# A change to a kernel

A Trainium2 kernel in raw Bass. Each change is traced through the code before it is run; then its result is given, and at the end why.

## The inputs

From the reference program:

~~~python
D_MODEL = 1024
BATCH = 1
SEQ = 128
DEPTH = 2
DEC_BATCH = 1
DEC_SEQ = 512
PAST_LEN = 128
GRID_W = 64
HEAD_DIM = 64
N_Q_HEADS = 8
N_KV_HEADS = 2
Q_PER_KV = N_Q_HEADS // N_KV_HEADS
ATTN_W = N_Q_HEADS * HEAD_DIM
KV_W = N_KV_HEADS * HEAD_DIM
WINDOW = 128
BLOCK = 128
ATTN_SCALE = 0.125
ROPE_THETA = 10000.0
NEG = -1e30
RWKV_HEADS = 4
RWKV_W = RWKV_HEADS * HEAD_DIM
DECAY_RANK = 64
ICLR_RANK = 64
GATE_RANK = 128
SHIFT_WIDTH = 3
DECAY_SCALE = 0.6065306597126334
GN_EPS = 64e-5
RWKV_IN_W = 3 * RWKV_W + GATE_RANK + 2 * DECAY_RANK + 2 * ICLR_RANK
RWKV_SPLITS = (RWKV_W, 2 * RWKV_W, 3 * RWKV_W, 3 * RWKV_W + GATE_RANK,
               3 * RWKV_W + GATE_RANK + 2 * DECAY_RANK)
FNET_GROUPS = 4
FNET_W = FNET_GROUPS * HEAD_DIM
MIX_W = ATTN_W + RWKV_W + FNET_W
IN_W = ATTN_W + 2 * KV_W + RWKV_IN_W + FNET_W
IN_SPLITS = (ATTN_W, ATTN_W + KV_W, ATTN_W + 2 * KV_W, ATTN_W + 2 * KV_W + RWKV_IN_W)
D_FF = -(-8 * D_MODEL // (3 * 256)) * 256
RMS_EPS = 1e-6
~~~

The reference program's inputs, by name, type and shape:

~~~text
x_prompt: float32 [1, 128, 1024]
x_sample: float32 [1, 512, 1024]
cache_k: float32 [1, 2, 128, 2, 64]
cache_v: float32 [1, 2, 128, 2, 64]
state_rwkv: float32 [1, 2, 2, 4, 64, 64]
c: float32 [1, 1024]
c_ctx: float32 [1024]
w_ada: float32 [2, 1024, 6144]
b_ada: float32 [2, 6144]
norm_mix_g: float32 [2, 1024]
norm_ffn_g: float32 [2, 1024]
w_in: float32 [2, 1024, 2176]
w_out: float32 [2, 1024, 1024]
attn_sink: float32 [2, 8]
rwkv_shift_w: float32 [2, 3, 1152]
rwkv_w0: float32 [2, 2, 256]
rwkv_w_up: float32 [2, 2, 64, 256]
rwkv_a0: float32 [2, 2, 256]
rwkv_a_up: float32 [2, 2, 64, 256]
rwkv_g_up: float32 [2, 128, 256]
rwkv_k_k: float32 [2, 256]
rwkv_k_a: float32 [2, 256]
rwkv_r_k: float32 [2, 4, 64]
rwkv_ln_g: float32 [2, 256]
rwkv_ln_b: float32 [2, 256]
ffn_w_in: float32 [2, 1024, 5632]
ffn_w_out: float32 [2, 2816, 1024]
norm_final_g: float32 [1024]
~~~

## The kernel

This version passes the check below. Parts that the changes do not touch are left out, as marked.

~~~python
import math
import numpy as np
import concourse.bass as bass
from concourse import mybir
from contextlib import ExitStack
D = 1024
NC_ = 128
NL = 512
T = NL + NC_
DEPTH = 2
KT = D // 128
DFF = 2816
# ... lines 13 to 15 left out
CH = 64
NCH = T // CH
LCH = NL // CH
DECAY = 0.6065306597126334
# ... lines 20 to 52 left out
    for i, (kind, _) in enumerate(CHUNKS):
# ... lines 54 to 72 left out
LAST_UNIT = {x[1]: n for n, x in enumerate(UNITS)}
def item_order():
    o = [("norm", 0), ("small", 0)]
    o += [("rw", m) for m in range(9)]
    o += [("q", 0), ("q", 1), ("swap", 0), ("q", 2), ("swap", 1), ("q", 3), ("swap", 2),
# ... lines 78 to 90 stand in the diff
        for i in range(FH * hf, FH * hf + FH):
            o += [("gate", i), ("up", i)]
        o += [("f2", m, hf) for m in range(KT)]
    return o
ATT_A = (0, 1)
ATT_B = (2, 3, 4)
ITEMS = item_order()
ITEM_AT = {x: i for i, x in enumerate(ITEMS)}
NITEM = len(ITEMS)
assert NITEM % 2 == 0 and len(ITEM_AT) == NITEM
def key_tiles(b):
    if b == 4:
        return [("lat", 4)]
    near = [("lat", t) for t in (b - 1, b, b + 1) if 0 <= t <= 3]
    return [("cache", 0)] + near if b == 3 else near + [("cache", 0)]
def key_runs(b):
    near = [t for kind, t in key_tiles(b) if kind == "lat"]
    runs = [("lat", near[0], len(near))]
# ... lines 109 to 114 stand in the diff
    return {0: (256, 640), 3: (0, 384)}.get(b, (128, 640))
GROUPS = [[(0, 0, 0), (1, 0, 1), (2, 1, 3), (3, 1, 2)],
          [(0, 0, 2), (1, 0, 3), (2, 1, 1), (3, 1, 0)],
          [(0, 0, 4), (2, 1, 4)]]
# ... lines 119 to 151 left out
class Signal:
    def __init__(self, sem, per_layer, primed=0):
        self.sem, self.per, self.made, self.primed = sem, per_layer, 0, primed
# ... lines 155 to 157 left out
    def upto(self, l, n):
        assert n + self.primed > 0
        return l * self.per + n + self.primed
    def check(self, name, extra=0):
        if self.made - extra != DEPTH * self.per:
            print("SIGNAL", name, "makes", self.made - extra, "in all, declared per layer", self.per)
        return self.made - extra == DEPTH * self.per
class Own:
    def __init__(self, eng, sem, per_layer):
        self.eng, self.sem, self.per, self.n, self.l, self.most = eng, sem, per_layer, 0, 0, 0
    def after(self, ins):
        self.n += 1
# ... lines 170 to 176 stand in the diff
    ALU = mybir.AluOpType
    ACT = mybir.ActivationFunctionType
    AX = mybir.AxisListType
    MUL, ADD, SUB, MAX = ALU.mult, ALU.add, ALU.subtract, ALU.max
    ctx = ExitStack()
    with ctx:
        def sb(name, shape):
            return ctx.enter_context(nc.sbuf_tensor(name, shape, f32))
        signals = {}
        def sig(name, per, primed=0):
            s = Signal(ctx.enter_context(nc.semaphore(name)), per, primed)
            signals[name] = s
            return s
        def sem(name):
            return ctx.enter_context(nc.semaphore(name))
# ... lines 192 to 199 left out
        attmask = sb("attmask", [128, 640])
        mats = sb("mats", [128, 5, 128])
        reset = sb("reset", [128, T])
        lora = sb("lora", [128, 3, 256])
        prow = sb("prow", [NPR, 128])
        par = sb("par", [128, NPR])
        cvec = sb("cvec", [128, 24])
        csil = sb("csil", [128, KT, 32])
        pick = sb("pick", [128, 2])
        csil_s = sb("csil_s", [128, 16])
# ... lines 210 to 215 stand in the diff
        end = sb("end", [128, 2, NCH])
# ... lines 217 to 225 stand in the diff
        s0in = sb("s0in", [128, 2, 128])
        with nc.sbuf_tensor("h", [128, KT, T], f32) as h, nc.sbuf_tensor("mix", [128, 25736], f32) as mix:
            pass
        def sbr(name, shape):
            return ctx.enter_context(nc.sbuf_tensor(name, shape, f32r))
        with ExitStack() as part:
            def sbp(name, shape):
                return part.enter_context(nc.sbuf_tensor(name, shape, f32r))
# ... lines 234 to 245 left out
        ident, swapm, onesD, ones64, mean64 = (mats[:, i, :] for i in range(5))
# ... lines 247 to 251 left out
        qt = rows(5760, 4)
        kt = mixv(8320, T)
        vtok = mixv(8960, T)
        uf = rows(9600, 2)
        S2 = rows(S2_AT, 2)
        CC = rows(12160, 2)
# ... lines 258 to 262 left out
        PB = 16006
# ... lines 264 to 271 left out
        UG = [mix[:, b + 1536:b + 1792].rearrange("p (h a t) -> p h a t", h=2, a=2) for b in pb]
        Qt = [mix[:, b + 1792:b + 1920].rearrange("p (c t) -> p c t", c=2) for b in pb]
        tA, tK, tB, tV = range(4)
        KA, KR, BA, BR = range(4)
        def a_and_w1(p, r, hd):
            at = pb[p] + 64 * hd
            return mix[r, at:at + 1280].rearrange("p (a t) -> p a t", t=640)[:, :, 0:64]
        def b_and_br(p, r, hd):
            at, step = pb[p] + 256 + 64 * hd, 704 + 192 * hd
# ... lines 281 to 288 stand in the diff
        yout = mix[:, 0:2 * D].rearrange("p (a t) -> p a t", a=2)
        PS = ctx.enter_context(nc.psum_tensor("PS", [128, 8, 512], f32))
        ps = [PS[:, i, :] for i in range(8)]
        ld_const = sem("ld_const")
# ... lines 293 to 295 left out
        ld_par = sig("ld_par", 16 * 6)
# ... lines 297 to 303 left out
        acc_ready = sig("acc_ready", NITEM)
        acc_free = [sig(f"acc_free{i}", NITEM // 2, primed=1) for i in range(2)]
# ... lines 306 to 318 left out
        rot_done = sig("rot_done", 5, primed=1)
# ... lines 320 to 322 left out
        kk_sq = sig("kk_sq", 2)
        rk_prod = sig("rk_prod", 2)
        cum_ready = sig("cum_ready", 2)
        exps_ready = sig("exps_ready", 2)
# ... lines 327 to 339 stand in the diff
        n2 = 2 * NPAIR
        s0_ps = sig("s0_ps", 4, primed=1)
        s0_sb = sig("s0_sb", 4)
        tok_ps, tok_sb = sig("tok_ps", n2), sig("tok_sb", n2)
# ... lines 344 to 362 left out
        def taken(e, l, name):
            i = ITEM_AT[name]
            e.wait_ge(acc_free[i % 2].sem, acc_free[i % 2].upto(l, i // 2 + 1))
# ... lines 366 to 378 left out
        def _(e):
# ... lines 380 to 386 left out
            for l in range(DEPTH):
                e.wait_ge(par_ready.sem, par_ready.upto(l, 0))
                def prm(at, n, src):
                    e.dma_start(prow[at:at + n, :], src.rearrange("(a p) -> a p", p=128)).then_inc(ld_prow(16), 16)
# ... lines 391 to 403 left out
                for n, (kind, i) in enumerate(CHUNKS):
# ... lines 405 to 422 left out
                    done = w_ready[sl]
                    def src(w, c0, n_):
# ... lines 425 to 435 left out
                    elif kind in ("k", "v", "fn"):
                        c0 = {"k": 512, "v": 640, "fn": 1920 + 128 * i}[kind]
# ... lines 438 to 445 left out
                    elif kind == "wo":
                        wo = I["w_out"]
                        c0 = 256 * i
# ... lines 449 to 471 left out
        def _(e):
            own = Own(e, pool_own, POOL_CHAIN)
# ... lines 474 to 483 left out
            for l in range(DEPTH):
# ... lines 485 to 505 left out
                def prep(t):
                    e.wait_ge(conv_out.sem, conv_out.upto(l, 9))
                    e.wait_ge(acc_ready.sem, acc_ready.upto(l, ITEM_AT[("w", t, 0)] + 1))
                    nc.gpsimd.tensor_scalar(KK, ush[:, 2 + t, :], par[:, PR_KK + t:PR_KK + t + 1], None,
                                            MUL).then_inc(kk_raw(), 1)
                    own.after(nc.gpsimd.tensor_tensor(e01[:, 1, :], ush[:, t, :], ush[:, 2 + t, :], MUL))
                    nc.gpsimd.tensor_scalar(e01[:, 1, :], e01[:, 1, :], par[:, PR_RK + t:PR_RK + t + 1], None,
                                            MUL).then_inc(rk_prod(), 1)
                    e.wait_ge(s0_ps.sem, s0_ps.upto(l, 2 * t))
                    for d in range(2):
                        for g in range(2):
                            e.dma_start(s0in[0:64, d, 64 * g:64 * g + 64],
                                        I["state_rwkv"][0, l, d, 2 * t + g]).then_inc(ld_state[t](16), 16)
                    e.wait_ge(exps_ready.sem, exps_ready.upto(l, t + 1))
                    e.wait_ge(kk_ready.sem, kk_ready.upto(l, t + 1))
                    rb = ush[:, t:t + 1, :].to_broadcast([128, 2, T])
                    kb = KK.unsqueeze(1).to_broadcast([128, 2, T])
                    nc.gpsimd.tensor_tensor(h[:, 2:4, :], h[:, 2:4, :], rb, MUL)
                    nc.gpsimd.tensor_tensor(h[:, 0:2, :], h[:, 0:2, :], kb, MUL).then_inc(ar_done(), 1)
# ... lines 525 to 538 left out
        def _(e):
            mm = nc.tensor.matmul
            tr = nc.tensor.transpose
# ... lines 542 to 555 left out
            for l in range(DEPTH):
                def begin(name):
                    i, lat, cx = acc_item(name)
                    e.wait_ge(acc_free[i % 2].sem, acc_free[i % 2].upto(l, i // 2))
                    return lat, cx
# ... lines 561 to 573 left out
                def ada_rows(j):
# ... lines 575 to 577 left out
                    for i in (2 * j, 2 * j + 1):
                        w = chunk(("ada", i))[:, 0:2048].rearrange("p (k c) -> p k c", k=KT)
                        at = 256 * (i % 2)
# ... lines 581 to 676 left out
                tr(cx[:, 128:256], kt[:, NL:T], ident).then_inc(acc_ready(), 1)
                lat, cx = begin(("ckT", 0))
                e.wait_ge(ld_par.sem, ld_par.upto(l, ld_par.per))
                tr(lat[:, 0:128], ckv[:, 0, :], ident).then_inc(acc_ready(), 1)
                whole(UNIT_OF[("fn", 1)])
                def prep(t):
                    if t == 0:
                        e.wait_ge(lora_in.sem, lora_in.upto(l, 1))
                    for kind, which, src in (("w", 0, 7), ("a", 1, 8)):
                        for d in range(2):
                            lat, cx = begin((kind, t, d))
                            both(lat, cx, lora[64 * d:64 * d + 64, which, 128 * t:128 * t + 128], 0, 1,
                                 ush[64 * d:64 * d + 64, src, :]).then_inc(acc_ready(), 1)
                    lat, cx = begin(("kk", t))
                    e.wait_ge(kk_sq.sem, kk_sq.upto(l, t + 1))
                    both(lat, cx, ones64, 0, 1, e01[:, 0, :]).then_inc(acc_ready(), 1)
                    lat, cx = begin(("bonus", t))
                    e.wait_ge(rk_prod.sem, rk_prod.upto(l, t + 1))
                    both(lat, cx, ones64, 0, 1, e01[:, 1, :]).then_inc(acc_ready(), 1)
# ... lines 696 to 699 left out
                for t in range(5):
# ... lines 701 to 704 left out
                    last.then_inc(acc_ready(), 1)
                tc_, ts_ = chunk(("dftc", 0)), chunk(("dfts", 0))
                for f in range(2):
                    lat, cx = begin(("ft2", f))
                    if f == 0:
                        taken(e, l, ("ft1", 3))
                        taken(e, l, ("ft1", 4))
                    for t in range(4):
                        mm(lat[:, :], Z[:, t, 256 * f:256 * f + 128], tc_[:, 512 * t:512 * t + 512],
                           start=(t == 0), stop=False)
                        mm(lat[:, :], Z[:, t, 256 * f + 128:256 * f + 256], ts_[:, 512 * t:512 * t + 512],
                           start=False, stop=(t == 3))
# ... lines 717 to 775 stand in the diff
                        e.wait_ge(acc_free[q_].sem, acc_free[q_].upto(l, (items_before + 1 - q_) // 2))
                    e.wait_ge(o_sb.sem, o_sb.upto(l, blocks_before))
                    e.wait_ge(scaled_ready.sem, scaled_ready.upto(l, ht + 1))
                    e.wait_ge(ar_done.sem, ar_done.upto(l, ht + 1))
                    e.wait_ge(ld_state[ht].sem, ld_state[ht].upto(l, 64))
                    rows_of = (slice(0, 64), slice(64, 128))
                    for d in range(2):
                        tr(ps[7][:, 64 * d:64 * d + 64], s0in[0:64, d, :], ident[0:64, 0:64]).then_inc(s0_ps(), 1)
                    for g, group in enumerate(GROUPS):
# ... lines 785 to 787 left out
                        for n, (p, d, t) in enumerate(group):
# ... lines 789 to 798 left out
                            tr(b1[:, 384:512], ush[:, 4 + ht, c], ident).then_inc(tok_ps(), 1)
                        for n, (p, d, t) in enumerate(group):
                            e.wait_ge(tok_sb.sem, tok_sb.upto(l, base + n + 1))
                            tiles = [(hd, rows_of[hd], ck, rows_of[ck], slice(128 * t + 64 * ck, 128 * t + 64 * ck + 64))
# ... lines 803 to 826 left out
                        for lv in range(1, 6):
                            at = 5 * base + (lv - 1) * ng
# ... lines 829 to 834 left out
                            for n, (p, d, t) in enumerate(group):
                                e.wait_ge(p1_sb.sem, p1_sb.upto(l, at + n + 1))
# ... lines 837 to 896 left out
                    e.wait_ge(y_sb.sem, y_sb.upto(l, pair_index(ht, 2, 2)))
                    for d in range(2):
                        last = tr(ps[6][0:64, 128 * d:128 * d + 128], St[:, d, 0, :], ident)
                    last.then_inc(fin_ps(), 1)
# ... lines 901 to 907 stand in the diff
                    both(lat, cx, mean64, 0, 1, ush[:, 2 + t, :]).then_inc(acc_ready(), 1)
                for t in range(2):
                    lat, cx = begin(("var", t))
                    e.wait_ge(ysq_ready.sem, ysq_ready.upto(l, t + 1))
                    both(lat, cx, mean64, 0, 1, e01[:, t, :]).then_inc(acc_ready(), 1)
                for t in range(2):
                    lat, cx = begin(("g", t))
                    both(lat, cx, lora[:, 2, 128 * t:128 * t + 128], 0, 1, ush[:, 6, :]).then_inc(acc_ready(), 1)
                taken(e, l, ("ft2", 0))
                taken(e, l, ("ft2", 1))
                e.wait_ge(o_sb.sem, o_sb.upto(l, 5))
                src_of = {0: qt[:, 0, :], 1: qt[:, 1, :], 2: qt[:, 2, :], 3: qt[:, 3, :],
                          4: ush[:, 2, :], 5: ush[:, 3, :], 6: uf[:, 0, :], 7: uf[:, 1, :]}
                def out(m, ks, first):
# ... lines 922 to 925 left out
                    if first + len(ks) == KT:
                        last.then_inc(acc_ready(), 1)
# ... lines 928 to 942 left out
            for k in range(KT):
                e.wait_ge(sq_ready.sem, sq_ready.upto(DEPTH, k + 1))
                mm(lat[:, :], onesD, S2[:, k % 2, 0:NL], start=(k == 0), stop=(k == KT - 1))
                mm(cx[:, 0:NC_], onesD, S2[:, k % 2, NL:T], start=(k == 0), stop=(k == KT - 1)).then_inc(
                    sq_used.sem if k < KT - 1 else acc_ready.sem, 1)
# ... lines 948 to 958 left out
        def _(e):
# ... lines 960 to 962 left out
            act(cvec[:, :], ps[6][:, 0:24], ACT.Copy).then_inc(c_ready, 1)
# ... lines 964 to 983 left out
            def norm_shift(l, which):
                dst = h_hi if which else in_hi
                for k in range(KT):
                    e.wait_ge(h_scaled.sem, h_scaled.upto(l, which * KT + k + 1))
                    for s, (a, b) in enumerate(STREAMS):
                        last = act(dst[:, k, a:b], h[:, k, a:b], ACT.Identity,
                                   bias=mod[:, 24 * which + k, s:s + 1])
                    last.then_inc(h_ready(), 1)
            e.wait_ge(xT_sb, 10)
            for l in range(DEPTH):
                def ready(name):
                    i, lat, cx = acc_item(name)
                    e.wait_ge(acc_ready.sem, acc_ready.upto(l, i + 1))
                    return acc_free[i % 2], lat, cx
# ... lines 998 to 1000 left out
                free, lat, cx = ready(("small", 0))
# ... lines 1002 to 1014 left out
                def ada_rows(j):
                    e.wait_ge(ada_done.sem, ada_done.upto(l, 2 * j + 2))
                    e.wait_ge(mcol_ps.sem, mcol_ps.upto(l, j))
                    act(mrow[:, :], ps[6 + j % 2][:, :], ACT.Copy).then_inc(mrow_sb(), 1)
                for m in range(9):
                    weight_high(m + 2)
                    free, lat, cx = ready(("rw", m))
# ... lines 1022 to 1028 left out
                    act(ush[:, m, TH:T], cx[:, 0:TH], ACT.Copy, scale=w1).then_inc(free(), 1)
                    if m % 2 == 1 or m == 8:
                        ada_rows(4 + m // 2)
                for r, name in enumerate((("q", 0), ("q", 1), ("q", 2), ("q", 3), ("k", 0))):
                    weight_high(UNIT_OF[name] + 2)
                    free, lat, cx = ready(name)
# ... lines 1035 to 1038 left out
                    else:
                        e.wait_ge(rot_cos.sem, rot_cos.upto(l, r - 1))
                        e.wait_ge(acc_ready.sem, acc_ready.upto(l, ITEM_AT[("swap", r - 2)] + 1))
                    act(raw[:, r % 2, 0:TH], lat[:, 0:TH], ACT.Copy, scale=sc)
                    act(raw[:, r % 2, TH:NL], cx[:, 0:NL - TH], ACT.Copy, scale=sc).then_inc(rot_raw(), 1)
                    act(dst, cx[:, NL - TH:TH], ACT.Copy, scale=sc).then_inc(free(), 1)
# ... lines 1045 to 1047 left out
                free, lat, cx = ready(("v", 0))
                act(KK[:, 0:TH], lat[:, 0:TH], ACT.Copy)
                act(KK[:, TH:T], cx[:, 0:TH], ACT.Copy).then_inc(free(), 1)
                ada_rows(11)
                def fcopy(f):
                    free, lat, cx = ready(("fn", f))
                    act(uf[:, f, 0:TH], lat[:, 0:TH], ACT.Copy)
                    act(uf[:, f, TH:T], cx[:, 0:TH], ACT.Copy).then_inc(free(), 1)
                fcopy(0)
                free, lat, cx = ready(("kvT", 0))
                act(vtok[:, 0:NL], lat[:, :], ACT.Copy)
                act(vtok[:, NL:T], cx[:, 0:128], ACT.Copy)
                act(kvout[:, :], cx[:, 128:256], ACT.Copy).then_inc(free(), 1)
                free, lat, cx = ready(("ckT", 0))
                act(kcT[:, :], lat[:, 0:128], ACT.Copy).then_inc(free(), 1)
# ... lines 1063 to 1066 left out
                def prep(t):
                    for kind, slot0 in (("w", None), ("a", 6)):
                        for d in range(2):
                            free, lat, cx = ready((kind, t, d))
                            bias = par[:, (PR_W0 if kind == "w" else PR_A0) + 2 * d + t:
                                       (PR_W0 if kind == "w" else PR_A0) + 2 * d + t + 1]
                            dst = S2[:, d, :] if kind == "w" else h[:, 6 + d, :]
                            act(dst[:, 0:NL], lat[:, :], ACT.Sigmoid, bias=bias)
                            act(dst[:, NL:T], cx[:, 0:NC_], ACT.Sigmoid, bias=bias).then_inc(free(), 1)
                    e.wait_ge(kk_raw.sem, kk_raw.upto(l, t + 1))
                    act(e01[:, 0, :], KK, ACT.Square).then_inc(kk_sq(), 1)
                    free, lat, cx = ready(("kk", t))
                    act(e01[:, 0, 0:NL], lat[:, :], ACT.Sqrt, bias=eps[:, 1:2])
                    act(e01[:, 0, NL:T], cx[:, 0:NC_], ACT.Sqrt, bias=eps[:, 1:2]).then_inc(free(), 1)
# ... lines 1081 to 1093 stand in the diff
                    act(Z[:, t, :], lat[:, :], ACT.Copy).then_inc(free(), 1)
                for f in range(2):
# ... lines 1096 to 1146 stand in the diff
                        ck = 0 if d == 0 else LCH - 1
                        act(St[:, d, 0, :], ps[7][:, 64 * d:64 * d + 64], ACT.Copy,
                            scale=emid[:, d, ck:ck + 1]).then_inc(s0_sb(), 1)
                    for g, group in enumerate(GROUPS):
                        base = pair_index(ht, g, 0)
                        ng = len(group)
                        for n, (p, d, t) in enumerate(group):
                            e.wait_ge(tok_ps.sem, tok_ps.upto(l, base + n + 1))
                            act(TOK[p].rearrange("p (b a) t -> p b (a t)", b=2), PS[:, 2 * p:2 * p + 2, 256:512],
                                ACT.Copy).then_inc(tok_sb(), 1)
                        for lv in range(6):
                            for n, (p, d, t) in enumerate(group):
                                e.wait_ge(xy_ps.sem, xy_ps.upto(l, 6 * base + lv * ng + n + 1))
                                act(XY[p].rearrange("p a t -> p (a t)"), ps[2 * p + 1][:, 0:256],
                                    ACT.Copy).then_inc(xy_sb(), 1)
                        for n, (p, d, t) in enumerate(group):
                            e.wait_ge(ug_ps.sem, ug_ps.upto(l, base + n + 1))
                            act(UG[p].rearrange("p h a t -> p (h a t)"), ps[2 * p][:, 0:256],
                                ACT.Copy).then_inc(ug_sb(), 1)
                    e.wait_ge(fin_ps.sem, fin_ps.upto(l, ht + 1))
                    if ht == 1:
                        e.wait_ge(fin_st.sem, fin_st.upto(l, 64))
# ... lines 1169 to 1175 stand in the diff
                    act(e01[:, t, :], ush[:, 2 + t, :], ACT.Square).then_inc(ysq_ready(), 1)
                for t in range(2):
                    free, lat, cx = ready(("var", t))
                    act(e01[:, t, 0:NL], lat[:, :], ACT.Sqrt, bias=eps[:, 2:3])
                    act(e01[:, t, NL:T], cx[:, 0:NC_], ACT.Sqrt, bias=eps[:, 2:3]).then_inc(free(), 1)
# ... lines 1181 to 1187 left out
                for u in range(NPROJ + 2, NUNIT + 2):
# ... lines 1189 to 1191 left out
                    if name[0] == "gate":
                        i = name[1]
                        i_, lat, cx = acc_item(name)
                        e.wait_ge(acc_ready.sem, acc_ready.upto(l, i_ + 1))
# ... lines 1196 to 1200 left out
            for k in range(KT):
                if k >= 2:
                    e.wait_ge(sq_used.sem, sq_used.upto(DEPTH, k - 1))
                act(S2[:, k % 2, :], x[:, k, :], ACT.Square).then_inc(sq_ready.sem, 1)
            e.wait_ge(acc_ready.sem, acc_ready.upto(DEPTH, 1))
            act(rot[:, 0:NL], ps[0][:, :], ACT.Sqrt, bias=eps[:, 0:1])
            act(rot[:, NL:T], ps[2][:, 0:NC_], ACT.Sqrt, bias=eps[:, 0:1]).then_inc(acc_free[0].sem, 1)
# ... lines 1208 to 1216 left out
        def _(e):
            own = Own(e, dve_own, DVE_CHAIN)
            V = nc.vector
            for s in signals.values():
                if s.primed:
                    e.sem_inc(s.sem, s.primed)
            e.wait_ge(c_ready, 2)
            e.wait_ge(mn_zero, 4)
            V.tensor_reduce(pick[:, :], ident.rearrange("p (j s) -> p s j", j=4)[:, 0:2, :], AX.X, ADD).then_inc(c_ready, 1)
# ... lines 1226 to 1229 left out
            def gains(l, which):
                g = par[:, (PR_NMIX, PR_NFFN)[which]:(PR_NMIX, PR_NFFN)[which] + 8].unsqueeze(2).to_broadcast([128, 8, 2])
                V.scalar_tensor_tensor(gain[:, which, :, :], mod[:, 24 * which + 8:24 * which + 16, :], 1.0, g,
                                       ADD, MUL).then_inc(gain_ready(), 1)
# ... lines 1234 to 1253 left out
            for l in range(DEPTH):
                own.l, own.n = l, 0
                def ready(name):
                    i, lat, cx = acc_item(name)
                    e.wait_ge(acc_ready.sem, acc_ready.upto(l, i + 1))
                    return acc_free[i % 2], lat, cx
# ... lines 1260 to 1282 left out
                for r in range(5):
                    free, lat, cx = ready(("swap", r))
                    dst = qt[:, r, 0:NL] if r < 4 else kt[:, 0:NL]
                    e.wait_ge(rot_done.sem, rot_done.upto(l, r))
                    V.tensor_tensor(rot[:, 0:NL], lat[:, :], rope[:, 1, :], MUL).then_inc(free(), 1)
                    taken(e, l, ("swap", r))
                    e.wait_ge(rot_cos.sem, rot_cos.upto(l, r + 1))
                    V.tensor_tensor(dst, dst, rot[:, 0:NL], ADD).then_inc(rot_done(), 1)
# ... lines 1291 to 1296 left out
                def prep(t, step):
                    c0 = CC[:, 0, :].rearrange("p (c t) -> p c t", t=CH)
                    c1 = CC[:, 1, :].rearrange("p (c t) -> p c t", t=CH)
# ... lines 1300 to 1317 left out
                    elif step == 4:
                        own.after(V.tensor_tensor(end[:, :, :], end[:, :, :], mid[:, :, :], SUB))
                        V.tensor_tensor(S2, CC, S2, SUB).then_inc(cum_ready(), 1)
# ... lines 1321 to 1328 left out
                    elif step == 8:
                        e.wait_ge(exps_ready.sem, exps_ready.upto(l, t + 1))
# ... lines 1331 to 1340 left out
                    elif step == 11:
                        own.after(V.tensor_tensor(h[:, 6:8, :], h[:, 6:8, :], h[:, 4:6, :], MUL))
                    elif step == 12:
                        own.after(V.tensor_tensor(h[:, 4:6, :], h[:, 4:6, :], CC, MUL))
                    elif step == 13:
                        own.after(V.scalar_tensor_tensor(h[:, 6:8, :], h[:, 6:8, :], -1.0,
                                                         KK.unsqueeze(1).to_broadcast([128, 2, T]), MUL, MUL))
                    elif step == 14:
                        e.wait_ge(ar_done.sem, ar_done.upto(l, t + 1))
# ... lines 1350 to 1382 stand in the diff
                        base = pair_index(ht, g, 0)
                        ng = len(group)
                        for n, (p, d, t) in enumerate(group):
                            e.wait_ge(prod_ps.sem, prod_ps.upto(l, base + n + 1))
                            V.tensor_tensor(P1[p], PS[:, 2 * p:2 * p + 2, 256:320],
                                            lvl[:, d, 0:1, :].to_broadcast([128, 2, 64]), MUL).then_inc(l0_sb(), 1)
                            V.tensor_tensor(LP[p].rearrange("p h (a b) t -> p h a (b t)", a=2),
                                            PS[:, 2 * p:2 * p + 2, 0:256].rearrange("p h (a t) -> p h a t", a=2),
                                            masks[:, d, :].unsqueeze(1).unsqueeze(1).to_broadcast([128, 2, 2, 128]),
                                            MUL).then_inc(lp_sb(), 1)
                            e.wait_ge(l0_sb.sem, l0_sb.upto(l, base + n + 1))
                            V.tensor_tensor(T0[p], P1[p], eye64[:, :].unsqueeze(1).to_broadcast([128, 2, 64]),
                                            ADD).then_inc(t0_sb(), 1)
                        for lv in range(1, 6):
                            at = 5 * base + (lv - 1) * ng
                            for n, (p, d, t) in enumerate(group):
                                e.wait_ge(p1_ps.sem, p1_ps.upto(l, at + n + 1))
# ... lines 1400 to 1416 left out
                        for i, (p, d, t, hf, ck) in enumerate(steps):
                            if needs_state(ck, d):
# ... lines 1419 to 1421 left out
                                V.scalar_tensor_tensor(St[:, d, 1 - slot, :], ps[2 * p + 1 - hf][:, 256:320],
                                                       dec[:, d, ck:ck + 1], MN[:, p, 1, hf, :], MUL,
                                                       ADD).then_inc(st_sb(), 1)
# ... lines 1425 to 1430 left out
                            c = slice(128 * t, 128 * t + 128)
# ... lines 1432 to 1435 left out
                            else:
                                e.wait_ge(y_sb.sem, y_sb.upto(l, base + n))
                                V.tensor_tensor(yc, yc, yp, ADD).then_inc(y_sb(), 1)
                        if g == 1:
# ... lines 1440 to 1446 stand in the diff
                    free, lat, cx = ready(("mean", t))
                    y = ush[:, 2 + t, :]
                    V.tensor_tensor(y[:, 0:NL], y[:, 0:NL], lat[:, :], SUB)
                    V.tensor_tensor(y[:, NL:T], y[:, NL:T], cx[:, 0:NC_], SUB).then_inc(free(), 1)
                for t in range(2):
                    y = ush[:, 2 + t, :]
                    taken(e, l, ("var", t))
                    own.after(V.reciprocal(e01[:, t, :], e01[:, t, :]))
# ... lines 1455 to 1458 left out
                    free, lat, cx = ready(("g", t))
                    V.tensor_tensor(y[:, 0:NL], y[:, 0:NL], lat[:, :], MUL)
                    V.tensor_tensor(y[:, NL:T], y[:, NL:T], cx[:, 0:NC_], MUL).then_inc(free(), 1)
                def residual(name, m, gate_at, split):
                    free, lat, cx = ready(name)
# ... lines 1464 to 1468 left out
                    last.then_inc(free(), 1)
# ... lines 1470 to 1472 left out
                for hf in range(2):
                    for i in range(FH * hf, FH * hf + FH):
# ... lines 1475 to 1479 left out
                        free, lat, cx = ready(("up", i))
                        V.tensor_tensor(tmp[:, 0:TH], tmp[:, 0:TH], lat[:, 0:TH], MUL)
                        V.tensor_tensor(tmp[:, TH:T], tmp[:, TH:T], cx[:, 0:TH], MUL).then_inc(free(), 1)
# ... lines 1483 to 1556 left out
    arrays, I, O = {}, {}, {}
# ... lines 1558 to 1560 left out
        I[name] = nc.dram_tensor("in_" + name, a.shape, f32, kind="ExternalInput").ap()
# ... lines 1562 to 1566 left out
~~~

## The check

Each version is built for the chip and then run in the instruction-level simulator with its race detector on. The run must end, and the outputs must be finite and agree with the reference within bounds. A version can fail by a data race, a semaphore race, a deadlock, NaN or inf, wrong values, a read of memory that it has not written, or a refusal by the build. The simulator fills memory that was never written with NaN and refuses most reads of bytes that still belong to an earlier tile.

## Change 1, to the kernel above

~~~diff
--- before.py
+++ after.py
@@ -78,13 +78,8 @@
           ("k", 0), ("swap", 3), ("v", 0), ("swap", 4), ("fn", 0), ("kvT", 0), ("ckT", 0), ("fn", 1)]
     def prep(t):
         return [("w", t, 0), ("w", t, 1), ("a", t, 0), ("a", t, 1), ("kk", t), ("bonus", t)]
-    def attn(blocks):
-        r = []
-        for b in blocks:
-            r += [("s", b, i) for i in range(8)]
-        return r
-    o += prep(0) + [("ft1", i) for i in range(5)] + [("ft2", 0), ("ft2", 1)] + attn(ATT_A)
-    o += prep(1) + attn(ATT_B)
+    o += prep(0) + [("ft1", i) for i in range(5)] + [("ft2", 0), ("ft2", 1)]
+    o += prep(1)
     o += [("mean", 0), ("mean", 1), ("var", 0), ("var", 1), ("g", 0), ("g", 1)]
     o += [("out", m) for m in range(KT)] + [("norm", 1)]
     for hf in range(2):
@@ -109,6 +104,10 @@
     if b < 4:
         runs.insert(0 if b == 3 else 1, ("cache", 0, 1))
     return runs
+ATT = [(b, j) for b in ATT_A + ATT_B for j in range(4)]
+NATT_A = 4 * len(ATT_A)
+NATT = len(ATT)
+PV_AT = 3
 def mask_cols(b):
     if b == 4:
         return 0, 128
@@ -170,7 +169,7 @@
         ins.then_inc(self.sem, 1)
         self.most = max(self.most, self.n)
         self.eng.wait_ge(self.sem, self.l * self.per + self.n)
-DVE_CHAIN, POOL_CHAIN = 153, 2
+DVE_CHAIN, POOL_CHAIN = 93, 2
 def build(nc, I, O):
     f32 = mybir.dt.float32
     f32r = mybir.dt.float32r
@@ -210,6 +209,7 @@
         mod = sb("mod", [128, 48, 2])
         gain = sb("gain", [128, 3, KT, 2])
         sink = sb("sink", [128, 8])
+        nsink = sb("nsink", [128, 8])
         omka = sb("omka", [128, 2])
         eps = sb("eps", [128, 3])
         mid = sb("mid", [128, 2, NCH])
@@ -217,9 +217,8 @@
         emid = sb("emid", [128, 2, NCH])
         eend = sb("eend", [128, 2, NCH])
         dec = sb("dec", [128, 2, NCH])
-        negm = sb("negm", [128, 2, 8])
-        den = sb("den", [128, 2, 8])
-        esk = sb("esk", [128, 2, 8])
+        negm = sb("negm", [128, 2, 4, 2])
+        den = sb("den", [128, 2, 4, 2])
         kcT = sb("kcT", [128, 128])
         ckv = sb("ckv", [128, 2, 128])
         kvout = sb("kvout", [128, 128])
@@ -281,8 +280,9 @@
             return mix[r, at:at + 2 * step].rearrange("p (a t) -> p a t", t=step)[:, :, 0:64]
         rope = mix[:, PB:PB + 1024].rearrange("p (a t) -> p a t", a=2)
         Z = mix[:, PB:PB + 2560].rearrange("p (a t) -> p a t", a=5)
-        Pm = mix[:, PB:PB + 2048].rearrange("p (a t) -> p a t", a=4)
-        PT = mix[:, PB + 2048:PB + 6144].rearrange("p (s c j t) -> p s c j t", s=2, c=4, j=4)
+        RAW_W = 516
+        Pm = mix[:, PB:PB + 6 * RAW_W].rearrange("p (m g t) -> p m g t", m=3, g=2)
+        PT = mix[:, PB + 6 * RAW_W:PB + 6 * RAW_W + 4096].rearrange("p (m c g t) -> p m c g t", m=4, c=4, g=2)
         stout = rot[0:64, 0:256].rearrange("p (a t) -> p a t", a=2)
         xin = mix[:, 0:5 * D].rearrange("p (a t) -> p a t", a=5)
         crow = mix[0:24, 5 * D:5 * D + 128]
@@ -327,13 +327,12 @@
         kk_ready = sig("kk_ready", 2)
         ar_done = sig("ar_done", 2)
         scaled_ready = sig("scaled_ready", 2)
-        p_ready = sig("p_ready", 40)
-        p_exp = sig("p_exp", 40)
-        den_ready = sig("den_ready", 40)
-        p_scaled = sig("p_scaled", 40)
-        pt_ps = sig("pt_ps", 40, primed=1)
-        pt_sb = sig("pt_sb", 40, primed=1)
-        pv_done = sig("pv_done", 10)
+        s_ps, s_sb = sig("s_ps", NATT), sig("s_sb", 2 * NATT)
+        nsink_ready = sig("nsink_ready", 1)
+        p_exp = sig("p_exp", NATT)
+        p_scaled = sig("p_scaled", 2 * NATT)
+        pt_ps, pt_sb = sig("pt_ps", 2 * NATT), sig("pt_sb", 2 * NATT)
+        pv_done = sig("pv_done", NATT)
         o_sb = sig("o_sb", 5)
         mn_zero = sem("mn_zero")
         ctx_zero = sig("ctx_zero", 2)
@@ -717,59 +716,59 @@
                     mm(cx[:, 0:128], Z[:, 4, 256 * f:256 * f + 128], tx_[:, 0:128], start=True, stop=False)
                     mm(cx[:, 0:128], Z[:, 4, 256 * f + 128:256 * f + 256], tx_[:, 128:256],
                        start=False, stop=True).then_inc(acc_ready(), 1)
-                def attention(blocks, done):
-                    seq = [(b, i) for b in blocks for i in range(8)]
-                    def scores(n):
-                        b, i = seq[n]
-                        j, g = i % 4, i // 4
-                        rowsl = slice(64 * g, 64 * g + 64)
-                        q = qt[rowsl, j, 128 * b:128 * b + 128]
-                        lat, cx = begin(("s", b, i))
+                def attention(first, last_pair, items_before):
+                    for q_ in range(2):
+                        e.wait_ge(acc_free[q_].sem, acc_free[q_].upto(l, (items_before + 1 - q_) // 2))
+                    def scores(m):
+                        b, j = ATT[m]
+                        if m - 2 >= first:
+                            e.wait_ge(s_sb.sem, s_sb.upto(l, 2 * (m - 1)))
                         at = 0
                         for kind, t, nt in key_runs(b):
                             w = 128 * nt
-                            src = kcT[rowsl, :] if kind == "cache" else kt[rowsl, 128 * t:128 * t + w]
-                            last = mm(lat[:, at:at + w], q, src, start=True, stop=True)
+                            for g in range(2):
+                                r = slice(64 * g, 64 * g + 64)
+                                src = kcT[r, :] if kind == "cache" else kt[r, 128 * t:128 * t + w]
+                                last = mm(ps[2 * (m % 2) + g][:, at:at + w], qt[r, j, 128 * b:128 * b + 128], src,
+                                          start=True, stop=True)
                             at += w
-                        last.then_inc(acc_ready(), 1)
-                    def transposes(n):
-                        b, i = seq[n]
-                        m = done + n
-                        e.wait_ge(p_scaled.sem, p_scaled.upto(l, m + 1))
-                        e.wait_ge(pt_sb.sem, pt_sb.upto(l, max(m - 1, 0)))
-                        for c in range(len(key_tiles(b))):
-                            last = tr(ps[4 + m % 2][:, 128 * c:128 * c + 128], Pm[:, m % 4, 128 * c:128 * c + 128],
-                                      ident)
-                        last.then_inc(pt_ps(), 1)
-                    def values(q):
-                        b, i = seq[4 * q]
-                        g = i // 4
-                        G = done // 4 + q
-                        nb = G // 2
-                        if g == 0 and nb >= 2:
-                            e.wait_ge(o_sb.sem, o_sb.upto(l, nb - 1))
-                        e.wait_ge(pt_sb.sem, pt_sb.upto(l, 4 * G + 4))
+                        last.then_inc(s_ps(), 1)
+                    def transposes(m):
+                        b, j = ATT[m]
+                        for g in range(2):
+                            n = 2 * m + g
+                            e.wait_ge(p_scaled.sem, p_scaled.upto(l, n + 1))
+                            if n >= 2:
+                                e.wait_ge(pt_sb.sem, pt_sb.upto(l, n - 1))
+                            for c in range(len(key_tiles(b))):
+                                last = tr(ps[4 + g][:, 128 * c:128 * c + 128], Pm[:, m % 3, g, 1 + 128 * c:129 + 128 * c],
+                                          ident)
+                            last.then_inc(pt_ps(), 1)
+                    def values(m):
+                        b, j = ATT[m]
+                        if j == 0 and b >= 2:
+                            e.wait_ge(o_sb.sem, o_sb.upto(l, b - 1))
+                        e.wait_ge(pt_sb.sem, pt_sb.upto(l, 2 * m + 2))
                         tiles = key_tiles(b)
                         for c, (kind, t) in enumerate(tiles):
-                            v = (ckv[:, 1, 64 * g:64 * g + 64] if kind == "cache"
-                                 else vtok[:, 128 * t + 64 * g:128 * t + 64 * g + 64])
-                            last = mm(ps[6 + nb % 2][64 * g:64 * g + 64, :], v,
-                                      PT[:, G % 2, c, :, :].rearrange("p j t -> p (j t)"),
-                                      start=(c == 0), stop=(c == len(tiles) - 1))
+                            for g in range(2):
+                                v = (ckv[:, 1, 64 * g:64 * g + 64] if kind == "cache"
+                                     else vtok[:, 128 * t + 64 * g:128 * t + 64 * g + 64])
+                                last = mm(ps[6 + b % 2][64 * g:64 * g + 64, 128 * j:128 * j + 128], v,
+                                          PT[:, m % 4, c, g, :], start=(c == 0), stop=(c == len(tiles) - 1))
                         last.then_inc(pv_done(), 1)
-                    nh = len(seq)
-                    for n in range(nh + 4):
-                        if n < nh:
-                            scores(n)
-                        if 0 <= n - 2 < nh:
-                            transposes(n - 2)
-                        if n >= 7 and n % 4 == 3:
-                            values((n - 7) // 4)
+                    for m in range(first, last_pair + PV_AT):
+                        if m < last_pair:
+                            scores(m)
+                        if first <= m - 2 < last_pair:
+                            transposes(m - 2)
+                        if first <= m - PV_AT < last_pair:
+                            values(m - PV_AT)
                 e.wait_ge(rot_done.sem, rot_done.upto(l, 5))
                 taken(e, l, ("kvT", 0))
                 taken(e, l, ("ckT", 0))
                 e.wait_ge(par_ready.sem, par_ready.upto(l, 1))
-                attention(ATT_A, 0)
+                attention(0, NATT_A, ITEM_AT[("w", 1, 0)])
                 nchain = [0]
                 def recurrence(ht, items_before, blocks_before):
                     for q_ in range(2):
@@ -901,7 +900,7 @@
                     e.wait_ge(fin_sb.sem, fin_sb.upto(l, ht + 1))
                 recurrence(0, ITEM_AT[("w", 1, 0)], 2)
                 prep(1)
-                attention(ATT_B, 16)
+                attention(NATT_A, NATT, ITEM_AT[("mean", 0)])
                 recurrence(1, ITEM_AT[("mean", 0)], 5)
                 for t in range(2):
                     lat, cx = begin(("mean", t))
@@ -1081,13 +1080,16 @@
                     free, lat, cx = ready(("bonus", t))
                     act(e01[:, 1, 0:NL], lat[:, :], ACT.Copy)
                     act(e01[:, 1, NL:T], cx[:, 0:NC_], ACT.Copy).then_inc(free(), 1)
-                def prep_exp(t):
-                    e.wait_ge(cum_ready.sem, cum_ready.upto(l, t + 1))
-                    act(h[:, 2:4, :], CC, ACT.Exp, scale=-DECAY)
-                    act(h[:, 4:6, :], CC, ACT.Exp, scale=DECAY)
-                    act(h[:, 0:2, :], S2, ACT.Exp, scale=-DECAY)
-                    act(emid[:, :, :], mid[:, :, :], ACT.Exp, scale=-DECAY)
-                    act(eend[:, :, :], end[:, :, :], ACT.Exp, scale=-DECAY).then_inc(exps_ready(), 1)
+                def prep_exp(t, part):
+                    if part == 0:
+                        e.wait_ge(cum_ready.sem, cum_ready.upto(l, t + 1))
+                        act(h[:, 4:6, :], CC, ACT.Exp, scale=DECAY)
+                        act(emid[:, :, :], mid[:, :, :], ACT.Exp, scale=-DECAY)
+                        act(eend[:, :, :], end[:, :, :], ACT.Exp, scale=-DECAY)
+                    elif part == 1:
+                        act(h[:, 2:4, :], CC, ACT.Exp, scale=-DECAY)
+                    else:
+                        act(h[:, 0:2, :], S2, ACT.Exp, scale=-DECAY).then_inc(exps_ready(), 1)
                 prep(0)
                 for t in range(5):
                     free, lat, cx = ready(("ft1", t))
@@ -1096,51 +1098,37 @@
                     free, lat, cx = ready(("ft2", f))
                     act(uf[:, f, 0:NL], lat[:, :], ACT.Copy)
                     act(uf[:, f, NL:T], cx[:, 0:128], ACT.Copy).then_inc(free(), 1)
-                def attention(blocks, done, t):
-                    seq = [(b, i) for b in blocks for i in range(8)]
-                    def pexp(n):
-                        b, i = seq[n]
-                        m = done + n
-                        w = 128 * len(key_tiles(b))
-                        e.wait_ge(p_ready.sem, p_ready.upto(l, m + 1))
-                        mx = negm[:, b % 2, i:i + 1]
-                        act(Pm[:, m % 4, 0:w], Pm[:, m % 4, 0:w], ACT.Exp, bias=mx,
-                            accum_out=den[:, b % 2, i:i + 1])
-                        act(esk[:, b % 2, i:i + 1], sink[:, i:i + 1], ACT.Exp, bias=mx).then_inc(p_exp(), 1)
-                    def pscale(n):
-                        b, i = seq[n]
-                        m = done + n
-                        w = 128 * len(key_tiles(b))
-                        e.wait_ge(den_ready.sem, den_ready.upto(l, m + 1))
-                        act(Pm[:, m % 4, 0:w], Pm[:, m % 4, 0:w], ACT.Copy,
-                            scale=den[:, b % 2, i:i + 1]).then_inc(p_scaled(), 1)
-                    def ptcopy(n):
-                        b, i = seq[n]
-                        m = done + n
+                def attention(first, last_pair, t):
+                    def pexp(m):
+                        b, j = ATT[m]
+                        w = 128 * len(key_tiles(b)) + 1
+                        for g in range(2):
+                            e.wait_ge(s_sb.sem, s_sb.upto(l, 2 * m + g + 1))
+                            last = act(Pm[:, m % 3, g, 0:w], Pm[:, m % 3, g, 0:w], ACT.Exp, scale=-1.0,
+                                       bias=negm[:, b % 2, j, g:g + 1], accum_out=den[:, b % 2, j, g:g + 1])
+                        last.then_inc(p_exp(), 1)
+                    def ptcopy(m):
+                        b, j = ATT[m]
                         nt = len(key_tiles(b))
-                        e.wait_ge(pt_ps.sem, pt_ps.upto(l, m + 1))
-                        if m >= 8:
-                            e.wait_ge(pv_done.sem, pv_done.upto(l, m // 4 - 1))
-                        act(PT[:, (m // 4) % 2, 0:nt, i % 4, :],
-                            ps[4 + m % 2][:, 0:128 * nt].rearrange("p (c t) -> p c t", c=nt),
-                            ACT.Copy).then_inc(pt_sb(), 1)
-                    nh = len(seq)
-                    for n in range(nh + 5):
-                        if n == 8:
-                            prep_exp(t)
-                        if n < nh:
-                            pexp(n)
-                        if 0 <= n - 1 < nh:
-                            pscale(n - 1)
-                        if 0 <= n - 3 < nh:
-                            ptcopy(n - 3)
-                        if n >= 12 and (n - 5) % 8 == 7:
-                            b, i = seq[n - 5]
-                            nb = (done + n - 5) // 8
-                            e.wait_ge(pv_done.sem, pv_done.upto(l, 2 * nb + 2))
-                            act(qt[:, :, 128 * b:128 * b + 128],
-                                ps[6 + nb % 2][:, :].rearrange("p (j t) -> p j t", j=4), ACT.Copy).then_inc(o_sb(), 1)
-                attention(ATT_A, 0, 0)
+                        if m >= 4:
+                            e.wait_ge(pv_done.sem, pv_done.upto(l, m - 3))
+                        for g in range(2):
+                            e.wait_ge(pt_ps.sem, pt_ps.upto(l, 2 * m + g + 1))
+                            act(PT[:, m % 4, 0:nt, g, :], ps[4 + g][:, 0:128 * nt].rearrange("p (c t) -> p c t", c=nt),
+                                ACT.Copy).then_inc(pt_sb(), 1)
+                    for m in range(first, last_pair + 4):
+                        if 3 <= m - first < 6:
+                            prep_exp(t, m - first - 3)
+                        if m < last_pair:
+                            pexp(m)
+                        if first <= m - 2 < last_pair:
+                            ptcopy(m - 2)
+                        if first <= m - 4 < last_pair and ATT[m - 4][1] == 3:
+                            b = ATT[m - 4][0]
+                            e.wait_ge(pv_done.sem, pv_done.upto(l, m - 3))
+                            act(qt[:, :, 128 * b:128 * b + 128], ps[6 + b % 2][:, :].rearrange("p (j t) -> p j t", j=4),
+                                ACT.Copy).then_inc(o_sb(), 1)
+                attention(0, NATT_A, 0)
                 def recurrence(ht):
                     for d in range(2):
                         e.wait_ge(s0_ps.sem, s0_ps.upto(l, 2 * ht + 2))
@@ -1169,7 +1157,7 @@
                     act(stout, ps[6][0:64, 0:256].rearrange("p (a t) -> p a t", a=2), ACT.Copy).then_inc(fin_sb(), 1)
                 recurrence(0)
                 prep(1)
-                attention(ATT_B, 16, 1)
+                attention(NATT_A, NATT, 1)
                 recurrence(1)
                 for t in range(2):
                     taken(e, l, ("mean", t))
@@ -1350,33 +1338,39 @@
                         taken(e, l, ("bonus", t))
                         V.tensor_tensor(ush[:, t, :], e01[:, 1, :], ush[:, 4 + t, :], MUL).then_inc(scaled_ready(), 1)
                         e.wait_ge(scaled_ready.sem, scaled_ready.upto(l, t + 1))
-                def attention(blocks, done, t):
-                    seq = [(b, i) for b in blocks for i in range(8)]
-                    def softmax_in(n):
-                        b, i = seq[n]
-                        m = done + n
+                def attention(first, last_pair, t):
+                    def softmax_in(m):
+                        b, j = ATT[m]
                         w = 128 * len(key_tiles(b))
                         c0, c1 = mask_cols(b)
-                        free, lat, cx = ready(("s", b, i))
-                        e.wait_ge(pt_ps.sem, pt_ps.upto(l, max(m - 3, 0)))
-                        V.tensor_tensor(Pm[:, m % 4, 0:w], lat[:, 0:w], attmask[:, c0:c1], ADD).then_inc(free(), 1)
-                        taken(e, l, ("s", b, i))
-                        mx = negm[:, b % 2, i:i + 1]
-                        own.after(V.tensor_reduce(mx, Pm[:, m % 4, 0:w], AX.X, MAX))
-                        V.tensor_scalar(mx, mx, sink[:, i:i + 1], -1.0, MAX, MUL).then_inc(p_ready(), 1)
-                    def denominator(n):
-                        b, i = seq[n]
-                        e.wait_ge(p_exp.sem, p_exp.upto(l, done + n + 1))
-                        dn = den[:, b % 2, i:i + 1]
-                        own.after(V.tensor_tensor(dn, dn, esk[:, b % 2, i:i + 1], ADD))
-                        V.reciprocal(dn, dn).then_inc(den_ready(), 1)
-                    for n in range(len(seq) + 1):
-                        if n < len(seq):
-                            softmax_in(n)
-                        if n >= 1:
-                            denominator(n - 1)
-                        prep(t, n)
-                attention(ATT_A, 0, 0)
+                        if m >= 3:
+                            e.wait_ge(pt_ps.sem, pt_ps.upto(l, 2 * (m - 2)))
+                        V.tensor_copy(Pm[:, m % 3, :, 0:1], nsink[:, j:8:4].unsqueeze(2))
+                        e.wait_ge(s_ps.sem, s_ps.upto(l, m + 1))
+                        for g in range(2):
+                            V.tensor_tensor_reduce(Pm[:, m % 3, g, 1:w + 1], ps[2 * (m % 2) + g][:, 0:w],
+                                                   attmask[:, c0:c1], -1.0, nsink[:, 4 * g + j:4 * g + j + 1],
+                                                   ADD, ALU.min, negm[:, b % 2, j, g:g + 1]).then_inc(s_sb(), 1)
+                    def normalise(m):
+                        b, j = ATT[m]
+                        w = 128 * len(key_tiles(b))
+                        e.wait_ge(p_exp.sem, p_exp.upto(l, m + 1))
+                        own.after(V.reciprocal(den[:, b % 2, j, :], den[:, b % 2, j, :]))
+                        for g in range(2):
+                            V.tensor_scalar(Pm[:, m % 3, g, 1:w + 1], Pm[:, m % 3, g, 1:w + 1],
+                                            den[:, b % 2, j, g:g + 1], None, MUL).then_inc(p_scaled(), 1)
+                    between = [(0, 1), (2, 3), (4, 5), (6,), (7,), (), (8, 9, 10), (11, 12), (13, 14)]
+                    for m in range(first, last_pair + 1):
+                        if m < last_pair:
+                            softmax_in(m)
+                        if m > first:
+                            normalise(m - 1)
+                        for step in between[m - first] if m - first < len(between) else ():
+                            prep(t, step)
+                e.wait_ge(ld_par.sem, ld_par.upto(l, ld_par.per))
+                V.tensor_scalar(nsink[:, :], sink[:, :], -1.0, None, MUL).then_inc(nsink_ready(), 1)
+                e.wait_ge(nsink_ready.sem, nsink_ready.upto(l, 1))
+                attention(0, NATT_A, 0)
                 nchain = [0]
                 def recurrence(ht):
                     for g, group in enumerate(GROUPS):
@@ -1440,7 +1434,7 @@
                             e.wait_ge(y_ps.sem, y_ps.upto(l, base + len(group)))
                             V.memset(St[:, :, 0, :], 0.0).then_inc(ctx_zero(), 1)
                 recurrence(0)
-                attention(ATT_B, 16, 1)
+                attention(NATT_A, NATT, 1)
                 recurrence(1)
                 e.wait_ge(y_sb.sem, y_sb.upto(l, y_sb.per))
                 for t in range(2):
~~~

### Trace

1. The hunks in order.
 - Item list: 40 ("s", b, i) items go, leaving prep(0), ft1, ft2, then prep(1). NITEM and acc_free counts shrink.
 - ATT holds 20 pairs (b, j), NATT_A = 8, PV_AT = 3.
 - DVE_CHAIN goes from 153 to 93.
 - nsink is added, negm and den become [2,4,2], and esk goes.
 - Pm becomes 3 slots × 2 × 516 at PB. PT becomes 4 × 4 × 2 × 128 at PB+3096.
 - Signals: s_ps, s_sb, nsink_ready, p_exp, p_scaled, pt_ps, pt_sb and pv_done, without priming.
 - PE attention: scores in ps[0..3], transposes in ps[4..5], values in ps[6..7].
 - ACT: prep_exp in three parts, pexp and ptcopy per pair.
 - DVE: copy of nsink, tensor_tensor_reduce, normalise, and the `between` table.

2. Counts. Old own.after calls in attention: 40 in softmax_in and 40 in denominator, so 80. New: 20 in normalise. 153 − 80 + 20 = 93, which matches. s_sb, p_scaled, pt_ps and pt_sb get 40 per layer; s_ps, p_exp and pv_done get 20. All equal their declarations. With 40 items fewer, NITEM stays even.

3. Sizes. b=1 and b=2 have four tiles, so w = 512 and pexp reads 513 of 516 columns. PT ends at PB + 3096 + 4096 = PB + 7192 = 23198, inside the 25736 columns. The pair buffers use offsets to 1920; their base list is in left-out lines, so the other tenants above PB+6144 cannot be listed.

4. Arithmetic. Pm gets −(score + mask), and negm is the minimum with −sink, i.e. −max. ACT computes exp(−Pm + negm) = exp(s − max). Column 0 holds −sink, giving exp(sink − max), so accum_out includes the sink term. `nsink[:, j:8:4]` picks heads j and 4+j, matching 4g+j. Transposes begin at column 1. The values agree, provided tensor_tensor_reduce takes its arguments in that order. Its inputs are one PSUM and one SBUF tensor, legal for VectorE.

5. PSUM. PE first waits acc_free for `(items_before + 1 - q_)//2`, the even and odd items already made. scores(2) waits s_sb 2, pair 0's two reads, before rewriting ps[0], ps[1]. scores(7) waits s_sb 12, pairs 0 to 5. The two g matmuls use different row halves but different banks. transposes(m), n=2m+g, waits pt_sb n−1, which covers n−2, the bank's previous user. In values the two g groups alternate in one bank, on partitions 0–63 and 64–127. Does one start clear the other? The Trainium skill's PSUM page gives the zero region as the bank × written quadrants, so the halves are independent, and successive j groups are closed before the next start.

6. Slots. softmax_in(3) waits pt_ps 2, both transposes of pair 0, before reusing slot 0. softmax_in(19) waits 34, pairs 0 to 16, and slot 1 last held pair 16. ptcopy(4) waits pv_done 1, pair 0. The o copy of b=0 at m=7 waits pv_done 4. values(16) waits o_sb 3, made at ACT m=15, while PE reaches it at m=19. These close.

7. Deadlock trips. PE m=2: scores(2) needs softmax_in(0); transposes(0) needs normalise(0), at DVE m=1, which needs pexp(0). ACT m=3 waits cum_ready, from step 4 at DVE m=2, which needs only pexp(1). Step 8 at DVE m=6 waits exps_ready from ACT m=5. values(m−3) at PE trip m needs ptcopy at ACT m−1. No cycle. The last B trip, m=20, runs normalise(19); steps 13 and 14 come at index 8 in both calls, so none is dropped.

8. Moved exps. ACT part 0 starts after cum_ready and pexp(2), so steps 5 and 6 may overlap the writes of h[:, 4:6], emid and eend. Previously steps up to 6 were ordered before exps through p_ready. The bodies of steps 5 and 6 are left out, so this stays unsettled.

9. First access to Pm in attention A. Before, the first write followed `ready(("s", b, i))`, and PE makes the scores after ft2. Now at m=0 the `if m >= 3` wait is skipped, and `V.tensor_copy(Pm[:, m % 3, :, 0:1], nsink...)` stands in front of `e.wait_ge(s_ps.sem, s_ps.upto(l, m + 1))`. It writes mix columns PB+0 and PB+516. Who else owns them? `Z = mix[:, PB:PB + 2560]`: PB+0 is Z[:, 0, 0], and PB+516 is Z[:, 1, 4]. ACT writes both with `act(Z[:, t, :], lat[:, :], ACT.Copy)` for t=0 and 1. PE reads both as stationary operands, Z[:, t, 256f:256f+128] with f=0, in ft2.

10. Does anything order DVE behind those accesses? The printed DVE path is the swap loop to r=4, ending in `rot_done`, then definitions, then `wait_ge(ld_par...)`, the nsink multiply, its own nsink_ready wait, and attention(0, ...). Step 0 of prep runs only after softmax_in(0), so no wait inside prep helps. rot_cos of r=4 and `taken(e, l, ("swap", r))` cover the rope reads of that region, but swap 4 precedes ft1 and ft2. PE's `rot_done` wait orders PE after DVE's fifth rotation, not after this copy. s_ps 1 would have ordered everything: PE issues scores(0) after ft2, with acc_free waits covering ACT's evacuations. It comes one instruction too late. Lines 1291 to 1296 are left out; the old code needed no ft2 wait there, since the score item supplied it.

11. Consequence. If the copy lands before ACT's Z writes, Z replaces the −sink columns and ft2 stays right, but pair 0's denominator is wrong. If it lands between those writes and PE's reads, two columns of ft2's operand are wrong. On every schedule DVE's write and ACT's write of PB+0 have no printed ordering chain. A race detector working from semaphores sees a write-write and a read-write conflict.

12. The same early copy at m=1 follows s_ps 1 of the previous trip, so it closes. At m=8 it writes PB+2064 and PB+2580. With pairs spaced by 1920 these would be in pair buffer 1, which the last group (p=0 and 2) does not use, and DVE passed group 1's y waits. That closes if the left-out bases have that spacing.

13. Other reads of new names: nsink is written behind ld_par and its own semaphore wait before any read. negm is written by the reduce that signals s_sb, and den by pexp before p_exp. These close.

14. Weighing. Pipeline counts and arithmetic hold. The fault met first is the unguarded column-0 copy at m=0, against ACT's Z writes and PE's ft2 reads; overlap with steps 5 and 6 is only a possibility. The forecast is a data race in layer 0, unless a left-out line already holds DVE behind ft2.

Verdict before the run: it fails with a data race (chance of passing: 22 in 100).

### Result

The version failed with a data race.

~~~text
RaceCondition: Single-core race (core 0)
WRITE(mix) without proper synchronization with prior op WRITE(mix) which is DVE instruction #92, but this WRITE is only synchronized with DVE instructions through #87.
Prior Instruction I-19604 : DVE TensorCopy wait:S[nsink_ready]>=1 out=[dt.float32@mix_set+16006:[[25736, 128], [516, 2]]] in=[dt.float32@nsink_set:[[8, 128], [4, 2]]] 
Current Instruction I-17360 : ACT Activation wait:S[acc_ready]>=33 out=[dt.float32@mix_set+16006:[[25736, 128], [1, 512]]] in=[dt.float32@PS_set:[[4096, 128], [1, 512]], 0, 1, 0] func=ActivationFunctionType.Copy  update:S[acc_free0]++1
~~~

## Trying a fix

Step 9 found this fault. DVE instruction #92 is the column-0 copy at m=0 (128 partitions, step 516 from 16006 = PB). The current ACT write is `Z[:, 0, :]`: ("ft1", 0) is item 32, hence `acc_ready>=33`, and ACT is synchronized only through DVE #87. The copy must follow the `s_ps` wait, which stands behind ft2.

~~~diff
--- before.py
+++ after.py
@@ -1346,6 +1346,6 @@
                         if m >= 3:
                             e.wait_ge(pt_ps.sem, pt_ps.upto(l, 2 * (m - 2)))
+                        e.wait_ge(s_ps.sem, s_ps.upto(l, m + 1))
                         V.tensor_copy(Pm[:, m % 3, :, 0:1], nsink[:, j:8:4].unsqueeze(2))
-                        e.wait_ge(s_ps.sem, s_ps.upto(l, m + 1))
                         for g in range(2):
                             V.tensor_tensor_reduce(Pm[:, m % 3, g, 1:w + 1], ps[2 * (m % 2) + g][:, 0:w],
~~~

PE issues scores(0) after ft2, which waited for ACT's Z evacuations, so `s_ps` orders the copy behind every write and read of Z. The same line guards pair 8 after the first recurrence. No count or size changes, and scores never depend on the copy, so no cycle arises. What stays open is a hidden fault: the earlier exps against the left-out prep steps 5 and 6, or PT against a left-out tenant. Passing is the likelier outcome. Chance of passing: 85 in 100.

The patched version passed the check.

The run confirms that the reordered wait removes the race and that no second fault showed in the simulator; the patched version was not run on a chip. The patch cures the fault and gives up only the copy's overlap with the wait for the scores. The forecast's "scores never depend on the copy" is false: scores(2) waits for `s_sb` 2, made by reduces that DVE issues behind pair 0's copy. scores(m) needs pairs up to m-2, so no cycle follows.

## Why change 1 failed

The rule, that two writes to the same bytes by different engines need an ordering, comes from the message. Before the change, `ready(("s", b, i))` stood ahead of the first `Pm` write and supplied it. The Trainium skill's architecture page calls unsynchronised access a real hazard, so a chip could compute wrong values (not run): Z overwrites the −sink columns, or ft2 reads −sink values, depending on timing.

The trace in hindsight. The forecast before the first run was right. Steps 9 and 10 decided it. Step 7 is false in one word: step 4 at DVE m=2 "needs only pexp(1)". softmax_in(2) stands before it and waits for s_ps 3, hence scores(2), which waits for s_sb 2. No cycle follows from that, and the patched version ran to the end. The doubt in step 10 about the left-out lines is settled by the message. Step 8's possible overlap rested on left-out bodies; that code is unchanged in the patched version, which the checker accepted, and this settles nothing about the chip. Step 3 left the bases of the pair buffers open, and step 12 assumed a spacing of 1920.

To carry over. When a change replaces a shared item queue with its own semaphores, find the first write to each buffer that overlays another view and check that a wait covering the former user's last access, directly or through other engines, stands before that write, even when it is a small side column.
